# A change to a kernel

A Trainium2 kernel in Tile. Each change is traced through the code before it is run; then its result is given, and at the end why.

## The inputs

From the reference program:

~~~python
D_MODEL = 1024
BATCH = 1
SEQ = 1024
DEPTH = 1
DEC_BATCH = 8
DEC_SEQ = 4
PAST_LEN = 256
PAGE_SIZE = 128
SB_HEADS = 8
SB_HEAD_DIM = D_MODEL // 16
SB_DIM = SB_HEADS * SB_HEAD_DIM
SB_Q_BLOCK = 128
SB_BIAS_LO = -7.0
SB_BIAS_HI = -5.0
GDN_HEADS = 4
GDN_HEAD_DIM = D_MODEL // 8
GDN_DIM = GDN_HEADS * GDN_HEAD_DIM
CONV_WIDTH = 4
CONV_DIM = 3 * GDN_DIM
GDN_CHUNK = 64
D_FF = 4 * D_MODEL
NORM_EPS = 1e-6
L2_EPS = 1e-6
IN_SPLITS = (SB_DIM, SB_DIM, SB_DIM, CONV_DIM, GDN_DIM, GDN_HEADS, GDN_HEADS, D_MODEL, D_MODEL)
IN_DIM = sum(IN_SPLITS)
kernel_name = "stickbreak_gdn_parallel_hybrid_step"
F32 = jnp.float32
~~~

The reference program's inputs, by name, type and shape:

~~~text
x_prompt: float32 [1, 1024, 1024]
x_sample: float32 [8, 4, 1024]
cache_k: float32 [1, 20, 128, 8, 64]
cache_v: float32 [1, 20, 128, 8, 64]
page_table: int32 [8, 2]
state_conv: float32 [1, 8, 3, 1536]
state_ssm: float32 [1, 8, 4, 128, 128]
norm_mix_w: float32 [1, 1024]
w_in: float32 [1, 1024, 5640]
sb_bias: float32 [1, 8]
conv_w: float32 [1, 4, 1536]
a_log: float32 [1, 4]
dt_bias: float32 [1, 4]
gdn_norm_w: float32 [1, 128]
w_pa: float32 [1, 512, 1024]
w_pb: float32 [1, 512, 1024]
w_o: float32 [1, 1024, 1024]
norm_mlp_w: float32 [1, 1024]
w_up: float32 [1, 1024, 4096]
w_down: float32 [1, 4096, 1024]
norm_final_w: float32 [1024]
~~~

## The kernel

This version passes the check below. Parts that the changes do not touch are left out, as marked.

~~~python
from contextlib import ExitStack
import concourse.bass as bass
import concourse.tile as tile
from concourse import mybir
from concourse.masks import make_identity
from concourse._compat import with_exitstack
F32 = mybir.dt.float32
F32R = mybir.dt.float32r
I32 = mybir.dt.int32
I64 = mybir.dt.int64
AF = mybir.ActivationFunctionType
ALU = mybir.AluOpType
AX = mybir.AxisListType
PSUM = bass.MemoryType.PSUM
DRAM = bass.MemoryType.DRAM
P = 128
D = 1024
NP = 1024
NS = 32
T = NP + NS
NSEQ = 8
NQ = 4
CH = [(0, 384), (384, 384), (768, 288)]
CX = [(0, 256), (256, 256), (512, 256), (768, 288)]
KT = D // P
FF = 4096
NH = 8
HD = 64
GH = 4
NC = NP // P
EPS = 1e-6
L2_EPS = 1e-6
@with_exitstack
def hybrid_step(ctx, tc, x_prompt, x_sample, cache_k, cache_v, page_table, state_conv, state_ssm,
# ... lines 35 to 39 left out
    V, S_, G, PE, SY = nc.vector, nc.scalar, nc.gpsimd, nc.tensor, nc.sync
    def pool(name, bufs=1, stack=ctx, side=None, space=None):
        kw = {} if space is None else {"space": space}
        if side is not None:
            kw["side"] = side
        return stack.enter_context(tc.tile_pool(name=name, bufs=bufs, reuse_waits="tile", **kw))
# ... lines 46 to 50 left out
    dr = ctx.enter_context(tc.tile_pool(name="dr", bufs=1, space=DRAM))
# ... lines 52 to 55 left out
    def dtile(name, f=False):
        if f:
            return psf.tile([P, 512], F32, tag="f", name=name)
        return psd.tile([P, 512], F32, tag="d", name=name)
    def gtile(name):
        return psg.tile([P, 512], F32, tag="g", name=name)
    def ttile(name):
        return pst.tile([P, 512], F32, tag="t", name=name)
# ... lines 64 to 67 left out
    nrow = sp.tile([8, P], F32, name="nrow", bufs=1)
    SY.dma_start(nrow, norm_mix_w.rearrange("o (k p) -> (o k) p", p=P))
    vrow = sp.tile([P, P], F32, name="vrow", bufs=1)
# ... lines 71 to 76 left out
    for t in range(9):
        xn = sp.tile([P, D], F32, tag="xn", name=f"xn{t}", bufs=9)
# ... lines 79 to 81 left out
    ident = cst.tile([P, P], F32, name="ident")
    make_identity(nc, ident)
    ones = cst.tile([P, P], F32, name="ones")
    V.memset(ones, 1.0)
    powc = cst.tile([P, 2], F32, name="powc")
    V.memset(powc[:, 0:1], -0.5)
    V.memset(powc[:, 1:2], 0.5)
    def tr(out, in_, k=P):
        PE.transpose(out, in_, ident[:k, :k])
    def rpow(out, in_, which, n):
        G.tensor_tensor(out, in_, powc[: out.shape[0], which:which + 1].to_broadcast([out.shape[0], n]), op=ALU.pow)
    wq = [None]
    def load_w(src, name, wp=wpool):
        st = wp.tile([P, 8, P], F32, tag="wst", name=f"ws_{name}", bufs=1)
# ... lines 96 to 98 left out
        hi = wp.tile([P, 8, P], F32R, tag="wh", name=f"wh_{name}")
        lo = wp.tile([P, 8, P], F32R, tag="wl", name=f"wl_{name}")
# ... lines 101 to 107 left out
    def dense(pt, wh, wl, xh, xl, n):
        nk = len(wh)
        for k in range(nk):
            PE.matmul(pt[:, :n], lhsT=wh[k], rhs=xh[k], start=(k == 0), stop=False)
            PE.matmul(pt[:, :n], lhsT=wh[k], rhs=xl[k], start=False, stop=False)
            PE.matmul(pt[:, :n], lhsT=wl[k], rhs=xh[k], start=False, stop=(k == nk - 1))
    def spill(name):
        if dbg is not None and name in dbg:
            return dbg[name]
        return dr.tile([KT, P, T], F32, name=name)
    xT_d, o_d, x1_d = spill("xT_d"), spill("o_d"), spill("x1_d")
    gA_d, gB_d = spill("gA_d"), spill("gB_d")
    z_d = dr.tile([GH, P, NP], F32, name="z_d")
    q_d = dr.tile([4, P, NP], F32, name="q_d")
    k_d = dr.tile([4, P, NP], F32, name="k_d")
    v_d = dr.tile([4, P, NC, P], F32, name="v_d")
    cg_d = dr.tile([GH, NC, P], F32, name="cg_d")
    ms_d = dr.tile([GH, 4, NC, 32, 32], F32, name="ms_d")
    tv_d = dr.tile([GH, 4, NC, 32, 32], F32, name="tv_d")
    nps = gtile("nps")
    tr(nps[:, :8], nrow, 8)
    nmw = cst.tile([P, 8], F32, name="nmw")
# ... lines 130 to 132 left out
    vec = cst.tile([P, P], F32, name="vec")
    V.tensor_copy(vec, vps[:, :P])
    mlw = vec[:, 8:16]
    def cwv(j, i):
        c = 16 + 12 * j + i
        return vec[:, c:c + 1]
    gnw = vec[:, 64:65]
    R = keep.tile([P, T], F32, name="R")
    rstd = cst.tile([P, 9], F32, name="rstd")
    sst_ = cst.tile([P, 9], F32, name="sst_")
    us = keep.tile([P, 12, NSEQ, 7], F32, name="us")
    cvs = keep.tile([P, 12, 27], F32, name="cvs")
    zs = keep.tile([P, GH, NS], F32, name="zs")
    gsm = keep.tile([NS, 1, GH], F32, name="gsm")
    bsm = keep.tile([NS, 1, GH], F32, name="bsm")
    qsT = keep.tile([P, 4, NS], F32, name="qsT")
    ksT = keep.tile([P, 4, NS], F32, name="ksT")
    vsT = keep.tile([P, 4, NS], F32, name="vsT")
    m84 = keep.tile([P, 8], F32, name="m84")
    blk = keep.tile([P, 32, 4], F32, name="blk")
    lblk = keep.tile([P, P], F32, name="lblk")
    ublk = keep.tile([P, P], F32, name="ublk")
# ... lines 155 to 159 left out
    for c in (3, 2, 1, 0):
        xhc[c] = xp.tile([P, KT, CX[c][1]], F32R, name=f"xh{c}")
        xlc[c] = xp.tile([P, KT, CX[c][1]], F32R, name=f"xl{c}")
# ... lines 163 to 165 left out
    def token_sum(t):
        n = P if t < 8 else NS
        junk = sp.tile([P, D], F32, tag="junk", name=f"junk{t}", bufs=1)
        S_.activation(junk[:n], xns[t][:n], AF.Square, accum_out=sst_[:n, t:t + 1])
        V.tensor_scalar(sst_[:n, t:t + 1], sst_[:n, t:t + 1], 1.0 / D, EPS, op0=ALU.mult, op1=ALU.add)
    def finish_r(t):
        n = P if t < 8 else NS
        rpow(rstd[:n, t:t + 1], sst_[:n, t:t + 1], 0, 1)
        dg = sp.tile([P, P], F32, tag="dg", name=f"dg{t}")
        V.tensor_scalar(dg[:n, :n], ident[:n, :n], rstd[:n, t:t + 1], None, op0=ALU.mult)
        prb = gtile(f"prb{t}")
        PE.matmul(prb[:, :n], lhsT=ones[:n, :], rhs=dg[:n, :n], start=True, stop=True)
        V.tensor_copy(R[:, t * P:t * P + n], prb[:, :n])
    for t in range(9):
# ... lines 180 to 182 left out
        xw = sp.tile([P, KT, P], F32, tag="xw", name=f"xw{t}")
        xs = sp.tile([P, KT, P], F32, tag="xs", name=f"xs{t}")
# ... lines 185 to 206 left out
    scp = sp.tile([24, 1536], F32, name="scp", bufs=1)
# ... lines 208 to 212 left out
    sctx.close()
    def proj(jobs, f=False, wp=wpool, ws=None):
        if ws is None:
            ws = [load_w(winv[:, :, col:col + P], name, wp) for col, name, _ in jobs]
        for c, (o, n) in enumerate(CX):
            for (wh, wl), (_, name, evac) in zip(ws, jobs):
                pt = dtile(f"pd_{name}_{c}", f)
                dense(pt, [wh[:, k] for k in range(KT)], [wl[:, k] for k in range(KT)],
                      [xhc[c][:, k] for k in range(KT)], [xlc[c][:, k] for k in range(KT)], n)
                evac(c, o, n, pt)
    gw = pool("gw", stack=gctx, side="right")
    gk = pool("gk", stack=gctx, side="right")
    lmask = gk.tile([P, P], F32, name="lmask")
# ... lines 226 to 228 left out
    sel4 = gk.tile([P, P], F32, name="sel4")
    idm = gk.tile([P, 32], F32, name="idm")
    V.tensor_reduce(idm, ident.rearrange("p (a i) -> p i a", i=32), axis=AX.X, op=ALU.add)
    V.tensor_copy(sel4.rearrange("p (a i) -> p a i", i=32), idm.unsqueeze(1).to_broadcast([P, 4, 32]))
    triu = gk.tile([P, P], F32, name="triu")
    V.memset(triu, 1.0)
    G.affine_select(triu, triu, pattern=[[1, P]], compare_op=ALU.is_ge, fill=0.0, base=0, channel_multiplier=-1)
    alr = cst.tile([P, GH], F32, name="alr")
    dtr = cst.tile([P, GH], F32, name="dtr")
# ... lines 238 to 241 left out
    abn = gk.tile([P, NC, 8], F32, name="abn")
    abs_ = gk.tile([NS, 8], F32, name="abs_")
    gn = gk.tile([P, NC, GH], F32, name="gn")
    beta = gk.tile([P, NC, GH], F32, name="beta")
    cg = gk.tile([P, NC, GH], F32, name="cg")
    ecg = gk.tile([P, NC, GH], F32, name="ecg")
    ncg = gk.tile([P, NC, GH], F32, name="ncg")
    egl = gk.tile([P, NC, GH], F32, name="egl")
    egc = gk.tile([P, NC, GH], F32, name="egc")
    def gates(a_in, b_in, g_out, beta_out, shp, name):
        n = shp[0]
        xx = gk.tile(shp, F32, name=f"xx{name}")
        V.tensor_tensor(xx, a_in, dtr[:n].unsqueeze(1).to_broadcast(shp), op=ALU.add)
        ax = gk.tile(shp, F32, name=f"ax{name}")
        S_.activation(ax, xx, AF.Abs)
        S_.activation(ax, ax, AF.Exp, scale=-1.0)
        S_.activation(ax, ax, AF.Ln, bias=1.0)
        V.scalar_tensor_tensor(xx.rearrange("p a b -> p (a b)"), xx.rearrange("p a b -> p (a b)"), 0.0,
                               ax.rearrange("p a b -> p (a b)"), op0=ALU.max, op1=ALU.add)
        V.tensor_tensor(g_out, xx, alr[:n].unsqueeze(1).to_broadcast(shp), op=ALU.mult)
        S_.activation(beta_out, b_in, AF.Sigmoid)
    def decays():
        abT = gk.tile([8, NP], F32, tag="t32", name="abT")
        abT2 = gk.tile([8, NS], F32, name="abT2")
        wabr = gk.tile([P, KT, 8], F32, tag="ob", name="wabr")
        nc.scalar.dma_start(wabr, winv[:, :, 3584:3592])
        wab = gk.tile([P, KT, 40], F32R, tag="tv", name="wab")
# ... lines 269 to 271 left out
        for c, (o, n) in enumerate(CX):
# ... lines 273 to 276 left out
            ab2 = gk.tile([8, 384], F32, tag="x2", name=f"ab2{c}")
# ... lines 278 to 308 left out
        cgT = gk.tile([32, P], F32, tag="jk", name="cgT")
        V.tensor_copy(cgT, pct[0:32, 0:P])
        SY.dma_start(cg_d.rearrange("h c p -> c h p"), cgT)
    def conv_job(i, name):
        up = uc.tile([P, NP + 3], F32, tag="up", name=f"up{name}", bufs=2)
        V.memset(up[:, 0:3], 0.0)
        cv = uc.tile([P, NP], F32, tag="cv", name=f"cv{name}", bufs=3)
# ... lines 316 to 329 left out
    def z_job(h):
        z = zp.tile([P, T], F32, tag="zz", name=f"z{h}")
        def evac(c, o, n, pt):
            V.tensor_tensor(z[:, o:o + n], pt[:, :n], R[:, o:o + n], op=ALU.mult)
            if c == 3:
                S_.activation(z, z, AF.Silu)
                G.tensor_copy(zs[:, h, :], z[:, NP:T])
                SY.dma_start(z_d[h], z[:, 0:NP])
        return 3072 + h * P, f"z{h}", evac
    def tr8(src, name, mk=ttile):
        ts_ = []
        for hf in range(2):
            pt = mk(f"t8_{name}_{hf}")
            for c in range(4):
                tr(pt[:, c * P:(c + 1) * P], src[:, (hf * 4 + c) * P:(hf * 4 + c + 1) * P])
            ts_.append(pt)
        return ts_
    def c8(ap):
        return ap.rearrange("p (c f) -> p c f", f=P)
    def odd(ap):
        return ap.rearrange("p (a b f) -> p a b f", b=2, f=32)[:, :, 1, :]
    def gdn_head(h):
# ... lines 352 to 360 left out
        jk_ = gk.tile([P, P], F32, tag="jk", name=f"jk{h}")
        rs_ = gk.tile([P, 64], F32, tag="rs_", name=f"rs_{h}")
        for i, (src, tag) in enumerate(((kT, "ms"), (qT, "tv"))):
            sq = gk.tile([P, NP], F32, tag=tag, name=f"sq{i}{h}")
            S_.activation(sq, src, AF.Square)
            for hf in range(2):
                sqt = gk.tile([P, 512], F32, tag="x2", name=f"sqt{i}{h}{hf}")
# ... lines 368 to 372 left out
        kn = gk.tile([P, NP], F32, tag="kn", name=f"kn{h}")
        sk = gk.tile([P, NC], F32, tag="sk", name=f"sk{h}", bufs=2)
        rq2 = gk.tile([P, NC], F32, tag="rq2", name=f"rq2{h}", bufs=2)
# ... lines 376 to 381 left out
        rk2 = gk.tile([P, NC], F32, tag="rk2", name=f"rk2{h}", bufs=2)
        V.reciprocal(rk2, sk)
        rk = gk.tile([P, NC], F32, tag="rk", name=f"rk{h}", bufs=2)
        rpow(rk, rk2, 1, NC)
        s1 = gk.tile([P, NC], F32, tag="s1", name=f"s1{h}", bufs=2)
        s2 = gk.tile([P, NC], F32, tag="s2", name=f"s2{h}", bufs=2)
        s3 = gk.tile([P, NC], F32, tag="s3", name=f"s3{h}", bufs=2)
# ... lines 389 to 392 left out
        E1 = gk.tile([P, NP], F32, tag="E1", name=f"E1{h}", bufs=2)
        E2 = gk.tile([P, NP], F32, tag="E2", name=f"E2{h}", bufs=2)
# ... lines 395 to 418 left out
        M, AT = E1, E2
        ms = gk.tile([32, 32, 32], F32, tag="ms", name=f"ms{h}")
        tv = gk.tile([32, 32, 32], F32, tag="tv", name=f"tv{h}")
# ... lines 422 to 428 left out
        for k in range(31):
            nr = 31 - k
            ob = gk.tile([32, 256], F32, tag="ob", name=f"ob{h}_{k}")
# ... lines 432 to 436 left out
        t32 = gk.tile([P, NP], F32, tag="t32", name=f"t32{h}")
# ... lines 438 to 441 left out
        vb = gk.tile([P, NP], F32, tag="vb", name=f"vb{h}")
# ... lines 443 to 445 left out
        qe = gk.tile([P, NP], F32, tag="cgb", name=f"cgb{h}")
# ... lines 447 to 449 left out
        U = gk.tile([P, NP], F32, tag="U", name=f"U{h}")
        V.transpose(U, t32)
        nw = gk.tile([P, NP], F32, tag="nw", name=f"nw{h}")
        cs_ = [slice(c * P, (c + 1) * P) for c in range(NC)]
        ml = gk.tile([P, NC, P], F32, tag="ms", name=f"ml{h}")
        V.tensor_tensor(ml, c8(M), lmask.unsqueeze(1).to_broadcast([P, NC, P]), op=ALU.mult)
        xf = gk.tile([P, NP], F32, tag="tv", name=f"xf{h}")
# ... lines 457 to 465 left out
        tz = gk.tile([32, NC, 32], F32, tag="ob", name=f"tz{h}")
# ... lines 467 to 472 left out
        x2 = gk.tile([64, 512], F32, tag="x2", name=f"x2{h}")
# ... lines 474 to 479 left out
        for hf in range(2):
            hs = slice(hf * 512, (hf + 1) * 512)
            p5 = gtile(f"wt{h}_{hf}")
            for i in range(4):
                c = hf * 4 + i
                kb = gk.tile([P, P], F32, tag="kb", name=f"kb{h}_{c}", bufs=2)
# ... lines 486 to 489 left out
        f_ = gk.tile([P, NC], F32, tag="f_", name=f"f{h}", bufs=2)
        st = None
        for c in range(NC):
# ... lines 493 to 497 left out
            y2 = gk.tile([P, P], F32, tag="y2", name=f"y2{h}_{c}", bufs=2)
            V.tensor_scalar(y2, p6[:, 0:P], egc[:, c, h:h + 1], None, op0=ALU.mult)
            yv = gk.tile([P, P], F32, tag="yv", name=f"yv{h}_{c}", bufs=2)
# ... lines 501 to 503 left out
            sn = gk.tile([P, P], F32, tag="st", name=f"st{h}_{c}", bufs=2)
# ... lines 505 to 516 left out
        zl = gk.tile([P, NP], F32, tag="cgb", name=f"zl{h}")
# ... lines 518 to 544 left out
    ms8 = dk.tile([P, NSEQ, NSEQ, 4], F32, name="ms8")
# ... lines 546 to 548 left out
    sst = dk.tile([P, NSEQ, GH, P], F32, name="sst")
    for s in range(NSEQ):
        SY.dma_start(sst[:, s], state_ssm[0, s].rearrange("h k v -> k h v"))
    cs = dk.tile([P, 12, NS], F32, name="cs")
    csv = cs.rearrange("p i (s t) -> p i s t", s=8)
    ct = dk.tile([P, 12, NS], F32, name="ct")
# ... lines 555 to 562 left out
    for b in range(3):
# ... lines 564 to 566 left out
        cvo = dk.tile([27, 512], F32, tag="cvo", name=f"cvo{b}")
# ... lines 568 to 575 left out
    for i, src in enumerate((qd, kd, vd)):
        tr(ptn[:, i * P:(i + 1) * P], src)
    qkv = dk.tile([P, 3 * P], F32, name="dqkv")
    S_.activation(qkv, ptn[:, 0:3 * P], AF.Copy)
    knd = qkv[:, P:2 * P]
    sq2 = dk.tile([P, 2, P], F32, name="dsq2")
    V.tensor_tensor(sq2.rearrange("p a b -> p (a b)"), qkv[:, 0:2 * P], qkv[:, 0:2 * P], op=ALU.mult)
    dss = dk.tile([P, 2], F32, name="dss")
    V.tensor_reduce(dss, sq2, axis=AX.X, op=ALU.add)
    V.tensor_scalar(dss, dss, L2_EPS, None, op0=ALU.add)
    drq2 = dk.tile([P, 1], F32, name="drq2")
    V.tensor_scalar(drq2, dss[:, 0:1], float(P), None, op0=ALU.mult)
    V.reciprocal(drq2, drq2)
    drk2 = dk.tile([P, 1], F32, name="drk2")
    V.reciprocal(drk2, dss[:, 1:2])
    drk = dk.tile([P, 1], F32, name="drk")
    rpow(drk, drk2, 1, 1)
    dg_ = dk.tile([P, 1], F32, name="dg_")
    db_ = dk.tile([P, 1], F32, name="db_")
# ... lines 595 to 597 left out
    gb = dk.tile([P, P], F32, name="dgb")
# ... lines 599 to 604 left out
    dcg = dk.tile([P, 2], F32, name="dcg")
    V.tensor_copy(dcg, pcd[:, 160:162])
    egb = dk.tile([P, 32], F32, name="egb")
    S_.activation(egb, pcd[:, P:P + 32], AF.Exp)
    dE = dk.tile([P, P], F32, name="dE")
# ... lines 610 to 612 left out
    dE1 = dk.tile([P, P], F32, name="dE1")
    V.tensor_tensor(dE1, dE, lblk, op=ALU.mult)
    V.tensor_tensor(dE, dE, ublk, op=ALU.mult)
    decg = dk.tile([P, 1], F32, name="decg")
    S_.activation(decg, dcg[:, 0:1], AF.Exp)
    degc = dk.tile([P, 1], F32, name="degc")
    V.tensor_tensor(degc, dcg[:, 1:2], dcg[:, 0:1], op=ALU.subtract)
    S_.activation(degc, degc, AF.Exp)
    ds1 = dk.tile([P, 1], F32, name="ds1")
    ds2 = dk.tile([P, 1], F32, name="ds2")
    ds3 = dk.tile([P, 1], F32, name="ds3")
# ... lines 624 to 629 left out
    dM = dk.tile([P, P], F32, name="dM")
    V.scalar_tensor_tensor(dM, pkk[:, 0:P], ds2, dE1, op0=ALU.mult, op1=ALU.mult)
    dA = dk.tile([P, P], F32, name="dA")
# ... lines 633 to 635 left out
    dMT = dk.tile([P, P], F32, name="dMT")
    V.tensor_copy(dMT, pmt[:, 0:P])
    pks = gtile("dks")
    for i, i0 in enumerate((4, 0)):
        kz = dk.tile([P, GH, NSEQ, NS], F32, tag="big", name=f"kz{i}")
# ... lines 641 to 646 left out
    dr_ = dk.tile([P, P], F32, name="dr_")
    V.tensor_scalar(dr_, qkv[:, 2 * P:3 * P], ds1, None, op0=ALU.mult)
    V.scalar_tensor_tensor(dr_, pks[:, 0:P], ds3, dr_, op0=ALU.mult, op1=ALU.add)
    dqs = dk.tile([P, P], F32, name="dqs")
    V.tensor_scalar(dqs, pks[:, P:2 * P], decg, None, op0=ALU.mult)
    dy = dr_
    for it in range(3):
        py = gtile(f"dy{it}")
        PE.matmul(py[:, 0:P], lhsT=dMT, rhs=dy, start=True, stop=True)
        dy = dk.tile([P, P], F32, tag="dyt", name=f"dyt{it}", bufs=2)
# ... lines 657 to 659 left out
    don = dk.tile([P, P], F32, name="don")
    V.tensor_tensor(don, pod[:, 0:P], dqs, op=ALU.add)
    dj = dk.tile([P, P], F32, name="dj")
    df = dk.tile([P, 1], F32, name="df")
# ... lines 664 to 672 left out
    dot = dk.tile([P, GH, NS], F32, name="dot")
# ... lines 674 to 676 left out
    dkp = dk.tile([P, P], F32, name="dkp")
    V.tensor_scalar(dkp, knd, degc, None, op0=ALU.mult)
    vexp = dk.tile([P, NSEQ, P], F32, tag="big", name="vexp")
# ... lines 680 to 695 left out
    sbb = cst.tile([P, NH], F32, name="sbb")
    nc.scalar.dma_start(sbb, sb_bias.to_broadcast([P, NH]))
    for p in range(4):
        for nm, col, keep_s in (("q", 0, qsT), ("k", 512, ksT), ("v", 1024, vsT)):
            f = fk.tile([P, T], F32, tag="ft", name=f"{nm}f{p}", bufs=3)
            def ev(c, o, n, pt, f=f):
                with tc.high_priority():
                    V.tensor_tensor(f[:, o:o + n], pt[:, :n], R[:, o:o + n], op=ALU.mult)
# ... lines 704 to 707 left out
            if nm != "q":
                nt = fk.tile([P, NP], F32, tag="ft", name=f"nt{nm}{p}", bufs=3)
# ... lines 710 to 715 left out
    idx = bk.tile([P, 16], I32, name="idx")
    nc.scalar.dma_start(idx, page_table.rearrange("s g -> (s g)").unsqueeze(0).to_broadcast([P, 16]))
    rowi = bk.tile([P, 16], I32, name="rowi")
    G.iota(rowi, pattern=[[0, 16]], base=0, channel_multiplier=1)
    V.tensor_scalar(idx, idx, P, None, op0=ALU.mult)
# ... lines 721 to 723 left out
    brow = bk.tile([P, 1], F32, name="brow")
    t48 = bk.tile([P, 8], F32, name="t48")
    V.tensor_tensor(t48, sbb, m84, op=ALU.mult)
    V.tensor_reduce(brow, t48, axis=AX.X, op=ALU.add)
    mnew = bk.tile([P, 4], F32, name="mnew")
    V.tensor_reduce(mnew, lblk.rearrange("p (b t) -> p t b", t=4), axis=AX.X, op=ALU.add)
    m4 = bk.tile([P, 4], F32, name="m4")
    V.tensor_reduce(m4, ident.rearrange("p (b t) -> p t b", t=4), axis=AX.X, op=ALU.add)
    sgrp = bk.tile([P, 4], F32, name="sgrp")
# ... lines 733 to 735 left out
    sel = bk.tile([P, 4, 4], F32, name="sel")
# ... lines 737 to 739 left out
    for nm, srcT, pt, dst in (("k", ksT, pns[0], nk_sample), ("v", vsT, pns[1], nv_sample)):
        for p in range(4):
            tr(pt[0:NS, p * P:(p + 1) * P], srcT[:, p, :])
        t_ = bk.tile([NS, 512], F32, name=f"{nm}s_nat")
# ... lines 744 to 747 left out
    qbd = bk.tile([P, NSEQ, 4, 8, 4], F32, name="qbd")
# ... lines 749 to 753 left out
    osT = bk.tile([P, 4, NS], F32, name="osT")
    vgs = {}
    for g in range(2):
        psc = ttile(f"dsc{g}")
        kts = []
        for s4 in range(4):
            s = 4 * g + s4
            kg = bk.tile([P, 2, 512], F32, tag="kg", name=f"kg{s}", bufs=2)
            for pg in range(2):
                G.indirect_dma_start(kg[:, pg, :], None, ckf, bass.IndirectOffsetOnAxis(ap=idx[:, 2 * s + pg:2 * s + pg + 1], axis=0))
            kt = bk.tile([P, 4, 260], F32, tag="kts", name=f"kts{s}", bufs=6)
# ... lines 765 to 772 left out
        for s4 in range(4):
            s = 4 * g + s4
            vgs[s] = vk.tile([P, 2, 512], F32, tag="vg", name=f"vg{s}", bufs=4)
# ... lines 776 to 782 left out
        ds_ = bk.tile([P, n], F32, tag="ds", name=f"ds{g}", bufs=2)
        S_.activation(ds_, psc[:, 0:n], AF.Sigmoid, bias=brow, scale=HD ** -0.5)
        V.tensor_tensor(ds_[:, 256:260], ds_[:, 256:260], mnew, op=ALU.mult)
        da = bk.tile([P, n], F32, tag="da", name=f"da{g}")
        V.tensor_scalar(da, ds_, -1.0, 1.0, op0=ALU.mult, op1=ALU.add)
        dp = bk.tile([P, n], F32, tag="dp", name=f"dp{g}")
# ... lines 789 to 791 left out
        wx = bk.tile([P, 8, 4], F32, tag="wx", name=f"wx{g}")
# ... lines 793 to 799 left out
        dw = bk.tile([P, 2, P], F32, tag="dw", name=f"dw{g}")
        S_.activation(dw.rearrange("p a b -> p (a b)"), pw[:, 0:2 * P], AF.Copy)
        dwn = bk.tile([32, P], F32, tag="dwn", name=f"dwn{g}")
# ... lines 803 to 811 left out
        om = bk.tile([P, 8, HD], F32, tag="om", name=f"om{g}")
# ... lines 813 to 822 left out
    def attn_load(hh):
        p, a = hh // 2, hh % 2
        rs = slice(64 * a, 64 * a + 64)
        qs = ak.tile([P, NP], F32R, tag="qs", name=f"qs{hh}")
        kh = ak.tile([P, NP], F32R, tag="kh", name=f"kh{hh}")
        kl = ak.tile([P, NP], F32R, tag="kl", name=f"kl{hh}")
        def load2(src, name):
            t_ = ak.tile([P, NP], F32, tag="qd", name=f"{name}{hh}", bufs=1)
            for r in range(2):
                SY.dma_start(t_[64 * r:64 * r + 64], src[p, rs])
            return t_
# ... lines 834 to 840 left out
    def weights(hh, i, qs, kh, kl):
        n = P * (i + 1)
        qsl = slice(i * P, n)
        s = ak.tile([P, NP], F32, tag="s", name=f"s{hh}_{i}", bufs=6)
# ... lines 845 to 852 left out
        am = ak.tile([P, NP], F32, tag="am", name=f"am{hh}_{i}", bufs=2)
        G.tensor_scalar(am[:, :n], s[:, :n], -1.0, 1.0, op0=ALU.mult, op1=ALU.add)
        pr = ak.tile([P, NP], F32, tag="pr", name=f"pr{hh}_{i}")
# ... lines 856 to 859 left out
        wt = ak.tile([P, NP], F32, tag="wt", name=f"wt{hh}_{i}", bufs=2)
# ... lines 861 to 867 left out
    def load_v(p):
        vn = ak.tile([P, NC, P], F32, tag="vn", name=f"vn{p}", bufs=2)
        SY.dma_start(vn, v_d[p])
        return vn
    def attn_head(hh, vn):
# ... lines 873 to 875 left out
        oT = ak.tile([P, NC // 2, P], F32, tag="oT", name=f"oT{hh}")
# ... lines 877 to 905 left out
    for j in range(KT):
        for b, gd in ((0, gA_d), (1, gB_d)):
            last = j == KT - 1 and b == 1
            gt = R if last else fk.tile([P, T], F32, tag="ft", name=f"gt{b}_{j}", bufs=3)
            def ev(c, o, n, pt, gt=gt):
                with tc.high_priority():
                    V.tensor_tensor(gt[:, o:o + n], pt[:, :n], R[:, o:o + n], op=ALU.mult)
# ... lines 913 to 916 left out
    ofb0 = zp.tile([P, 4, 256], F32, tag="zz", name="ofb0")
# ... lines 918 to 921 left out
    oah3 = oa3.tile([P, T], F32R, name="oah3")
    oal3 = oa3.tile([P, T], F32R, name="oal3")
    tbp = pool("tbp", stack=tbctx)
    z2p = pool("z2p", stack=tbctx)
    ofs = oa3.tile([P, NS], F32, name="ofs")
# ... lines 927 to 932 left out
    def dense4(pt, w_, jj, xh_, xl_, n):
        cs_ = slice(jj * P, (jj + 1) * P)
        dense(pt, [w_[0][:, k, cs_] for k in range(4)], [w_[1][:, k, cs_] for k in range(4)], xh_, xl_, n)
    tbs = [tbp.tile([P, T], F32, name=f"tb{j}") for j in range(KT)]
# ... lines 937 to 939 left out
    def ob_tiles(c):
        obh[c] = obp.tile([P, 4, CX[c][1]], F32R, name=f"obh{c}")
        obl[c] = obp.tile([P, 4, CX[c][1]], F32R, name=f"obl{c}")
# ... lines 943 to 947 left out
    for c, (o, n) in enumerate(CX):
        if c == 0:
            continue
        for k in range(4):
            st = obp.tile([P, 288], F32, tag="of", name=f"ofb{c}{k}", bufs=3)
# ... lines 953 to 976 left out
    for k in range(2):
        st = (zp if k == 0 else z2p).tile([P, T], F32, tag="zz", name=f"ofa{k}")
# ... lines 979 to 991 left out
    for k in range(3):
        oh = oap.tile([P, T], F32R, name=f"oah{k}")
        ol = oap.tile([P, T], F32R, name=f"oal{k}")
        if k == 2:
            st = oap.tile([P, T], F32, name="ofa2")
# ... lines 997 to 1000 left out
        V.tensor_tensor(ol, st, oh.bitcast(F32), op=ALU.subtract)
# ... lines 1002 to 1004 left out
    for jp in range(4):
        wa = load_w(wpav[:, :, jp * 256:(jp + 1) * 256], f"pa{jp}")
        for jj in range(2):
            j = 2 * jp + jj
            mh = mp.tile([P, T], F32R, name=f"mh{j}")
            ml_ = mp.tile([P, T], F32R, name=f"ml{j}")
            ga = gap.tile([P, T], F32, tag="ga", name=f"ga{j}")
# ... lines 1012 to 1029 left out
    HN = T // 2
    QN = T // 4
# ... lines 1032 to 1043 left out
    h_d = dr.tile([FF // P, P, T], F32, name="h_d")
    NPL = 3
    hc_d = dr.tile([FF // P // 2 - NPL, 7, P, HN], F32, name="hc_d")
    def by_group(ap, g):
        return ap.rearrange("p (h g n) -> p g h n", h=2, g=2)[:, g]
    def split(src, hi, lo):
        S_.activation(hi, src, AF.Copy)
        V.tensor_tensor(lo, src, hi.bitcast(F32), op=ALU.subtract)
    def load_8(src, name):
        wh = wop.tile([P, 8, P], F32R, tag="wh", name=f"wh_{name}")
        wl = wop.tile([P, 8, P], F32R, tag="wl", name=f"wl_{name}")
        for q in range(2):
            qs_ = slice(4 * q, 4 * q + 4)
            st = wop.tile([P, 4, P], F32, tag="wst", name=f"ws_{name}{q}")
            SY.dma_start(st, src[:, qs_, :])
            with tc.high_priority():
                split(st, wh[:, qs_], wl[:, qs_])
        return [wh[:, k] for k in range(KT)], [wl[:, k] for k in range(KT)]
    sqa = [None, None]
    xks = {}
    def out_proj(g):
        sqa[g] = nrm.tile([P, 2, QN], F32, tag="sqa", name=f"sqa{g}")
        for j in range(KT):
            wh, wl = load_8(wov[:, :, j * P:(j + 1) * P], f"wo{g}{j}")
            xr = tp.tile([P, 2, QN], F32, tag="xr", name=f"xr{g}{j}", bufs=3)
# ... lines 1069 to 1078 left out
            if (g, kk) not in xks:
                xks[g, kk] = xkp.tile([P, 2, 2, 2, QN], F32, tag="xk", name=f"xk{g}{kk}")
# ... lines 1081 to 1083 left out
            else:
                sq = tp.tile([P, 2, QN], F32, tag="sq", name=f"sq{g}{j}")
                S_.activation(sq, xr, AF.Square)
                V.tensor_tensor(sqa[g], sqa[g], sq, op=ALU.add)
    TN = QN // 3
    Xh, Xl = [[None] * 8, [None] * 8], [[None] * 8, [None] * 8]
    def blocks(g):
        for i in range(8 - g):
            Xh[g][i] = xg[g].tile([P, 4, QN], F32R, name=f"Xh{g}{i}")
            Xl[g][i] = xg[g].tile([P, 4, QN], F32R, name=f"Xl{g}{i}")
    def norm(g):
# ... lines 1095 to 1098 left out
        rs2 = nrm.tile([P, 6], F32, name=f"rs2{g}")
        R2 = nrm.tile([P, 2, QN], F32, tag="R2", name=f"R2{g}")
        with tc.high_priority():
            V.tensor_scalar(rs2[:TN], pss[:TN, 0:6], 1.0 / D, EPS, op0=ALU.mult, op1=ALU.add)
            rpow(rs2[:TN], rs2[:TN], 0, 6)
            for h in range(2):
                prb = gtile(f"pr2{g}{h}")
                for i in range(3):
                    dg = nrm.tile([P, TN], F32, tag="dg2", name=f"dg2{g}{h}{i}", bufs=2)
# ... lines 1108 to 1110 left out
        for kk in range(2):
# ... lines 1112 to 1116 left out
            x11, x12, x21, x22 = xk[:, :, 0, 0], xk[:, :, 0, 1], xk[:, :, 1, 0], xk[:, :, 1, 1]
            def put(i, src):
                ks_ = slice(2 * kk, 2 * kk + 2)
                split(src, Xh[g][i][:, ks_], Xl[g][i][:, ks_])
# ... lines 1121 to 1133 left out
    NF = FF // P // 2
    mk4 = [lambda n_: dtile(n_), lambda n_: dtile(n_, True), gtile, ttile]
    bank = [0]
    def next_bank(name):
        bank[0] += 1
        return mk4[bank[0] % 4](name)
    def up_plain(f, g):
        wh, wl = load_8(wuv[:, :, f * P:(f + 1) * P], f"up{f}")
        t = up_.tile([P, 7, QN], F32, tag="t", name=f"tp{f}{g}")[:, 0:2]
        for h, (i, ii) in enumerate(((0, 1), (7, 6))):
            pt = next_bank(f"pu{f}{g}_{h}")
            dense(pt, wh, wl, [Xh[g][i][:, k] for k in range(4)] + [Xh[g][ii][:, k] for k in range(4)],
                  [Xl[g][i][:, k] for k in range(4)] + [Xl[g][ii][:, k] for k in range(4)], QN)
            S_.activation(t[:, h], pt[:, :QN], AF.Relu)
        S_.activation(t, t, AF.Square)
        SY.dma_start(by_group(h_d[f], g), t)
    def up_weights(f):
        a = wop.tile([P, 8, P], F32, tag="wh", name=f"ua{f}")
        b = wop.tile([P, 8, P], F32, tag="wl", name=f"ub{f}")
        SY.dma_start(a, wuv[:, :, f * P:(f + 1) * P])
        SY.dma_start(b, wuv[:, :, (f + NF) * P:(f + NF + 1) * P])
        s1 = u7b.tile([P, 4, P], F32, tag="us1", name=f"us1{f}")
        out = []
        def put(src):
            i = len(out)
            up = u7b if i < 3 else u7a
            hi = up.tile([P, 4, P], F32R, tag=f"uh{i}", name=f"uh{f}_{i}")
            lo = up.tile([P, 4, P], F32R, tag=f"ul{i}", name=f"ul{f}_{i}")
            split(src, hi, lo)
            out.append(([hi[:, k] for k in range(4)], [lo[:, k] for k in range(4)]))
        a11, a12, a21, a22 = a[:, 0:4], a[:, 4:8], b[:, 0:4], b[:, 4:8]
        put(a11)
        put(a12)
        V.tensor_tensor(s1, a21, a22, op=ALU.add)
        V.tensor_tensor(a21, a11, a21, op=ALU.subtract)
        V.tensor_tensor(a11, s1, a11, op=ALU.subtract)
        put(a11)
        put(a21)
        put(s1)
        put(a22)
        V.tensor_tensor(a12, a12, a11, op=ALU.subtract)
        put(a12)
        return out
    def up_products(w7, f, g):
# ... lines 1178 to 1183 left out
        t = up_.tile([P, 7, QN], F32, tag="t", name=f"t{f}{g}")
        u1, u2 = t[:, 2], t[:, 5]
        S_.activation(u1, p1, AF.Copy)
        with tc.high_priority():
            V.tensor_tensor(t[:, 0], p2, u1, op=ALU.add)
            V.tensor_tensor(u1, p6, u1, op=ALU.add)
# ... lines 1190 to 1195 left out
        for r in range(2):
            S_.activation(rows[r], rows[r], AF.Relu)
            S_.activation(rows[r], rows[r], AF.Square)
            if f < NPL:
                SY.dma_start(by_group(h_d[f + NF * r], g), rows[r])
        if f >= NPL:
            V.tensor_tensor(t[:, 4], t[:, 3], t[:, 0], op=ALU.subtract)
            V.tensor_tensor(t[:, 3], t[:, 6], t[:, 3], op=ALU.subtract)
            V.tensor_tensor(t[:, 2], t[:, 6], t[:, 4], op=ALU.subtract)
            V.tensor_tensor(t[:, 5], t[:, 2], t[:, 1], op=ALU.subtract)
            SY.dma_start(hc_d[f - NPL, :, :, g * QN:(g + 1) * QN].rearrange("i p n -> p i n"), t)
    out_proj(0)
    blocks(0)
# ... lines 1209 to 1211 left out
    mctx.close()
    uctx = ExitStack()
    xg[1] = pool("xg1", stack=xg_ctx[1], side="right")
    blocks(1)
    up_ = pool("up_", 2, stack=uctx, side="right")
    u7b = pool("u7b", stack=uctx, side="right")
    norm(1)
    for f in range(NPL):
        up_plain(f, 0)
        up_plain(f + NF, 0)
    kxctx.close()
    u7a = pool("u7a", stack=uctx)
    for f in range(NPL, NF):
        w7 = up_weights(f)
        for g in range(2):
            up_products(w7, f, g)
        if f < 2 * NPL:
            up_products(up_weights(f - NPL), f - NPL, 1)
    uctx.close()
    xg_ctx[1].close()
    woctx.close()
    xg_ctx[0].close()
    nctx.close()
    fctx, mxctx, rwctx = ExitStack(), ExitStack(), ExitStack()
    h2 = pool("h2", 12, stack=fctx)
    w2 = pool("w2", 8, stack=fctx)
    fp = pool("fp", stack=fctx)
    acp = pool("acp", stack=mxctx)
    rw = pool("rw", 5, stack=rwctx, side="right")
    wdf = w_down[0].rearrange("(f p) n -> f p n", p=P)
    HJ = KT // 2
    HD2 = D // 2
    def split2(tl):
        S_.activation(tl[:, 0], tl[:, 1].bitcast(F32), AF.Copy)
        V.tensor_tensor(tl[:, 1], tl[:, 1].bitcast(F32), tl[:, 0].bitcast(F32), op=ALU.subtract)
    def load_h(src, name):
        tl = h2.tile([P, 2, HN], F32R, tag="h", name=name)
        SY.dma_start(tl[:, 1].bitcast(F32), src)
        split2(tl)
        return tl
    PARTS = {"a11": (0, 0), "a21": (0, 1), "a22": (1, 1), "a12": (1, 0)}
    def load_part(q, f, nm):
        r, c = PARTS[nm]
        return SY.dma_start(q[nm], wdf[f + NF * r, :, c * HD2:(c + 1) * HD2])
    def quarters(f):
        return {nm: rw.tile([P, HD2], F32, tag=nm, name=f"{nm}_{f}") for nm in ("a11", "a21", "s1", "a22", "a12")}
    def weight_part(q, f, i):
        if i == 1:
            V.tensor_tensor(q["s1"], q["a21"], q["a22"], op=ALU.add)
        elif i == 2:
            V.tensor_tensor(q["a21"], q["a11"], q["a21"], op=ALU.subtract)
            V.tensor_tensor(q["a11"], q["s1"], q["a11"], op=ALU.subtract)
        elif i == 3:
            V.tensor_tensor(q["a12"], q["a12"], q["a11"], op=ALU.subtract)
        src = q[("a11", "a12", "a11", "a21", "s1", "a22", "a12")[i]]
        tl = w2.tile([P, 2, HD2], F32R, tag="w", name=f"w{f}_{i}")
        S_.activation(tl[:, 0], src, AF.Copy)
        V.tensor_tensor(tl[:, 1], src, tl[:, 0].bitcast(F32), op=ALU.subtract)
        return tl
    ys = [None] * KT
    acc = {}
    def half(ap, h):
        return ap[:, h * HN:(h + 1) * HN]
    def targets(i, j):
        if i == 1:
            return half(ys[j], 0)
        if i == 6:
            return half(ys[j], 1)
        if i == 5:
            return half(ys[j + HJ], 0)
        return acc[i, j]
    def combine(i, j):
        def add(out, x):
            V.tensor_tensor(out, out, x, op=ALU.add)
        if i == 1:
            add(half(ys[j], 0), acc[0, j])
        elif i == 2:
            add(acc[2, j], acc[0, j])
        elif i == 3:
            add(acc[3, j], acc[2, j])
            add(half(ys[j + HJ], 0), acc[3, j])
            add(half(ys[j + HJ], 1), acc[3, j])
        elif i == 4:
            add(half(ys[j + HJ], 1), acc[4, j])
            add(acc[2, j], acc[4, j])
            add(half(ys[j], 1), acc[2, j])
    groups = [list(range(3, 7)), list(range(7, 11)), list(range(11, 16))]
    for gi, fs in enumerate(groups):
        qs2 = [quarters(f) for f in fs]
        for q, f in zip(qs2, fs):
            mark = load_part(q, f, "a11")
        for i in range(7):
            with tc.issue_after(mark.ins):
                hs = [load_h(hc_d[f - NPL, i], f"hc{f}_{i}") for f in fs]
            if i == 0:
                for nm in ("a21", "a22", "a12"):
                    for q, f in zip(qs2, fs):
                        mk_ = load_part(q, f, nm)
                    if nm == "a22" and gi == 0:
                        mark = mk_
            ws = [weight_part(q, f, i) for q, f in zip(qs2, fs)]
            if gi == 0 and i == 1:
                for j in range(KT):
                    ys[j] = fp.tile([P, T], F32, name=f"y{j}")
                    SY.dma_start(ys[j], x1_d[j])
            for j in range(HJ):
                if gi == 0 and i in (0, 2, 3, 4):
                    acc[i, j] = acp.tile([P, HN], F32, name=f"acc{i}_{j}")
                cs_ = slice(j * P, (j + 1) * P)
                for n in range(2):
                    ns_ = slice(n * QN, (n + 1) * QN)
                    pt = next_bank(f"pw{gi}{i}_{j}{n}")
                    dense(pt, [w[:, 0, cs_] for w in ws], [w[:, 1, cs_] for w in ws], [h[:, 0, ns_] for h in hs],
                          [h[:, 1, ns_] for h in hs], QN)
                    dst = targets(i, j)[:, ns_]
                    with tc.high_priority():
                        if gi == 0 and i in (0, 2, 3, 4):
                            S_.activation(dst, pt[:, :QN], AF.Copy)
                        elif i == 5:
                            V.tensor_tensor(dst, dst, pt[:, :QN], op=ALU.subtract)
                        else:
                            V.tensor_tensor(dst, pt[:, :QN], dst, op=ALU.add)
                if gi == len(groups) - 1:
                    combine(i, j)
    mxctx.close()
    rwctx.close()
    wlp = pool("wlp", stack=fctx, side="right")
    lp = pool("lp", 3, stack=fctx)
    fl = list(range(NPL)) + list(range(NF, NF + NPL))
    wd = [wlp.tile([P, 2, D], F32R, name=f"wd{f}") for f in fl]
    hid = [[], []]
    for c in range(2):
        for i, f in enumerate(fl):
            cs_ = slice(c * HD2, (c + 1) * HD2)
            st = wlp.tile([P, HD2], F32, tag="wst", name=f"wds{f}_{c}", bufs=3)
            SY.dma_start(st, wdf[f, :, cs_])
            S_.activation(wd[i][:, 0, cs_], st, AF.Copy)
            V.tensor_tensor(wd[i][:, 1, cs_], st, wd[i][:, 0, cs_].bitcast(F32), op=ALU.subtract)
            if c == 0:
                hid[0].append(load_h(half(h_d[f], 0), f"hp{f}_0"))
    hid[1] = [load_h(half(h_d[f], 1), f"hp{f}_1") for f in fl]
    sa = lp.tile([P, T], F32, name="sa", bufs=1)
    sl = lp.tile([P, T], F32, name="sl", bufs=1)
    stages = [[0, 1], [2, 3], [4, 5], [6, 7, 8]]
    bk2 = [lambda n_: dtile(n_), lambda n_: dtile(n_, True)]
    for c, tiles in enumerate(stages):
        o, o2 = c * QN, c % 2 * QN
        for j in range(KT):
            cs_ = slice(j * P, (j + 1) * P)
            pt = bk2[j % 2](f"pv{c}_{j}")
            hs = hid[c // 2]
            dense(pt, [w[:, 0, cs_] for w in wd], [w[:, 1, cs_] for w in wd], [h[:, 0, o2:o2 + QN] for h in hs],
                  [h[:, 1, o2:o2 + QN] for h in hs], QN)
            yv_ = ys[j][:, o:o + QN]
            with tc.high_priority():
                V.tensor_tensor(yv_, pt[:, :QN], yv_, op=ALU.add)
            if j == 0:
                S_.activation(sa[:, o:o + QN], yv_, AF.Square)
            else:
                sb_ = lp.tile([P, QN], F32, tag="sb", name=f"sb{c}_{j}") if j < KT - 1 else sl[:, o:o + QN]
                S_.activation(sb_, yv_, AF.Square)
                if j < KT - 1:
                    V.tensor_tensor(sa[:, o:o + QN], sa[:, o:o + QN], sb_, op=ALU.add)
            S_.activation(yv_, yv_, AF.Copy, scale=vec[:, 65 + j:66 + j])
        pf = bk2[0](f"pf{c}")
        fr = lp.tile([P, 3], F32, tag="fr", name=f"fr{c}", bufs=2)
        V.memset(fr, 1.0)
        m = len(tiles)
        for i, t in enumerate(tiles):
            n = P if t < 8 else NS
            PE.matmul(pf[:n, i:i + 1], lhsT=sa[:, t * P:t * P + n], rhs=ones[:, 0:1], start=True, stop=False)
            PE.matmul(pf[:n, i:i + 1], lhsT=sl[:, t * P:t * P + n], rhs=ones[:, 0:1], start=False, stop=True)
# ... lines 1384 to 1387 left out
        for i, t in enumerate(tiles):
            n = P if t < 8 else NS
            fo = lp.tile([P, D], F32, tag="fo", name=f"fo{t}")
            for hf in range(2):
                pt = (gtile, ttile)[hf](f"fin{t}_{hf}") if i < 2 else dtile(f"fin{t}_{hf}", hf == 1)
                for j in range(4):
                    tr(pt[:n, j * P:(j + 1) * P], ys[4 * hf + j][:, t * P:t * P + n])
                if hf == 0:
                    S_.activation(fo[:n, 0:512], pt[:n], AF.Copy, scale=fr[:n, i:i + 1])
                else:
                    V.tensor_scalar(fo[:n, 512:1024], pt[:n], fr[:n, i:i + 1], None, op0=ALU.mult)
            SY.dma_start(y_prompt[0, t * P:t * P + P, :] if t < 8 else y_sample.rearrange("s t d -> (s t) d"), fo[:n])
    fctx.close()
_INS = ['x_prompt', 'x_sample', 'cache_k', 'cache_v', 'page_table', 'state_conv', 'state_ssm', 'norm_mix_w', 'w_in',
        'sb_bias', 'conv_w', 'a_log', 'dt_bias', 'gdn_norm_w', 'w_pa', 'w_pb', 'w_o', 'norm_mlp_w', 'w_up', 'w_down',
        'norm_final_w']
_OUTS = [(1, 1024, 1024), (8, 4, 1024), (1, 1, 8, 128, 8, 64), (1, 1, 8, 128, 8, 64), (1, 8, 4, 8, 64), (1, 8, 4, 8, 64),
         (1, 1, 3, 1536), (1, 8, 3, 1536), (1, 1, 4, 128, 128), (1, 8, 4, 128, 128)]
def kernel(**inputs):
    import numpy as _np
    import concourse.bacc as _bacc
    from concourse.bass_utils import run_bass_kernel_spmd as _run
    nc = _bacc.Bacc("TRN2", target_bir_lowering=False, num_devices=1)
    arrays, args = {}, []
    for name in _INS:
        a = _np.ascontiguousarray(inputs[name])
        arrays[f"in_{name}_dram"] = a
        args.append(nc.dram_tensor(f"in_{name}_dram", a.shape, mybir.dt.from_np(a.dtype), kind="ExternalInput").ap())
    for i, shape in enumerate(_OUTS):
        args.append(nc.dram_tensor(f"out_{i}_dram", shape, F32, kind="ExternalOutput").ap())
    with tile.TileContext(nc, schedule_with_timeline_sim=True) as tc:
        hybrid_step(tc, *args)
    r = _run(nc, [arrays], core_ids=[0])
    return tuple(r.results[0][f"out_{i}_dram"] for i in range(len(_OUTS)))
~~~

## The check

Each version is built for the chip and then run in the instruction-level simulator with its race detector on. The run must end, and the outputs must be finite and agree with the reference within bounds. A version can fail by a data race, a semaphore race, a deadlock, NaN or inf, wrong values, a read of memory that it has not written, or a refusal by the build. The simulator fills memory that was never written with NaN and refuses most reads of bytes that still belong to an earlier tile. Tile gives a tile its slot at its first write; tiles of one tag take their slots in the order in which the code first writes them, while other ready work may be reordered; a deadlock over slots is found when the kernel is built. The race detector takes semaphore waits and drains, with what follows from them, as order. Queue order serves between TensorE's matmuls and transposes, except in the row-tile case below; on another engine it does not order a compute instruction's write after an earlier compute instruction's read, whatever the distance. It also counts as data races, when nothing orders them, two engines on one PSUM bank and 32-partition quadrant, reads included; two matmuls from different row tiles of one tiling mode into one bank and quadrant; and two Pool instructions in which different Q7 cores both read or both write the same 16 partitions, the cores being counted from each operand's start partition. A wait on an engine's compute instruction covers its earlier compute instructions. Most reads of SBUF or PSUM bytes last written under another tensor's name are refused, padding included.

## Change 1, to the kernel above

~~~diff
--- before.py
+++ after.py
@@ -1241,15 +1241,16 @@
     wdf = w_down[0].rearrange("(f p) n -> f p n", p=P)
     HJ = KT // 2
     HD2 = D // 2
+    hq = [None]
     def split2(tl):
         S_.activation(tl[:, 0], tl[:, 1].bitcast(F32), AF.Copy)
         V.tensor_tensor(tl[:, 1], tl[:, 1].bitcast(F32), tl[:, 0].bitcast(F32), op=ALU.subtract)
     def load_h(src, name):
         tl = h2.tile([P, 2, HN], F32R, tag="h", name=name)
-        SY.dma_start(tl[:, 1].bitcast(F32), src)
+        hq[0] = SY.dma_start(tl[:, 1].bitcast(F32), src)
         split2(tl)
         return tl
-    PARTS = {"a11": (0, 0), "a21": (0, 1), "a22": (1, 1), "a12": (1, 0)}
+    PARTS = {"a11": (0, 0), "a12": (1, 0), "a21": (0, 1), "a22": (1, 1)}
     def load_part(q, f, nm):
         r, c = PARTS[nm]
         return SY.dma_start(q[nm], wdf[f + NF * r, :, c * HD2:(c + 1) * HD2])
@@ -1295,25 +1296,37 @@
             add(half(ys[j + HJ], 1), acc[4, j])
             add(acc[2, j], acc[4, j])
             add(half(ys[j], 1), acc[2, j])
+    YLOAD = {1: (0, 0), 3: (HJ, 0), 4: (0, 1), 6: (HJ, 1)}
+    last_q = [None]
+    def queued(load):
+        with ExitStack() as st:
+            if last_q[0] is not None:
+                st.enter_context(tc.issue_after(last_q[0].ins))
+            r = load()
+        last_q[0] = hq[0] if isinstance(r, bass.AP) or not hasattr(r, "ins") else r
+        return r
     groups = [list(range(3, 7)), list(range(7, 11)), list(range(11, 16))]
     for gi, fs in enumerate(groups):
         qs2 = [quarters(f) for f in fs]
-        for q, f in zip(qs2, fs):
-            mark = load_part(q, f, "a11")
+        if gi:
+            for q, f in zip(qs2, fs):
+                for nm in PARTS:
+                    load_part(q, f, nm)
         for i in range(7):
-            with tc.issue_after(mark.ins):
-                hs = [load_h(hc_d[f - NPL, i], f"hc{f}_{i}") for f in fs]
-            if i == 0:
-                for nm in ("a21", "a22", "a12"):
-                    for q, f in zip(qs2, fs):
-                        mk_ = load_part(q, f, nm)
-                    if nm == "a22" and gi == 0:
-                        mark = mk_
+            hs, ws = [None] * len(fs), [None] * len(fs)
+            for n, (q, f) in enumerate(zip(qs2, fs)):
+                if gi == 0 and i < 3:
+                    for nm in (("a11",), ("a12",), ("a21", "a22"))[i]:
+                        queued(lambda: load_part(q, f, nm))
+            for n, f in enumerate(fs):
+                hs[n] = queued(lambda: load_h(hc_d[f - NPL, i], f"hc{f}_{i}")) if gi == 0 else load_h(hc_d[f - NPL, i], f"hc{f}_{i}")
             ws = [weight_part(q, f, i) for q, f in zip(qs2, fs)]
-            if gi == 0 and i == 1:
-                for j in range(KT):
-                    ys[j] = fp.tile([P, T], F32, name=f"y{j}")
-                    SY.dma_start(ys[j], x1_d[j])
+            if gi == 0 and i == 0:
+                ys[:] = [fp.tile([P, T], F32, name=f"y{j}") for j in range(KT)]
+            if gi == 0 and i in YLOAD:
+                j0, h = YLOAD[i]
+                for j in range(j0, j0 + HJ):
+                    queued(lambda: SY.dma_start(half(ys[j], h), half(x1_d[j], h)))
             for j in range(HJ):
                 if gi == 0 and i in (0, 2, 3, 4):
                     acc[i, j] = acp.tile([P, HN], F32, name=f"acc{i}_{j}")
~~~

### Trace

1. The diff, hunk by hunk.
   - Hunk 1a adds the list `hq`. `load_h` now stores its DMA handle in `hq[0]`. The buffer is `h2` tag "h" (12 slots of [P, 2, 528]).
   - Hunk 1b reorders `PARTS` to a11, a12, a21, a22. The values are unchanged.
   - Hunk 2a adds `YLOAD`, `last_q` and `queued`, which puts SP DMAs behind the previous one through `tc.issue_after`.
   - Hunk 2b: the up-front a11 loads and the a21/a22/a12 loads at `i == 0` go. Groups 1 and 2 load all four parts before the loop. Group 0 loads a11 at i=0, a12 at i=1, a21 and a22 at i=2. The buffers are `rw` tags "a11", "a12", "a21", "a22", 5 slots each.
   - Hunk 2c: the `hs` loads are chained in group 0 and free in the others.
   - Hunk 2d: the `ys` tiles are created at i=0 and filled in halves at i = 1, 3, 4, 6, from `x1_d`.

2. `PARTS` order. `load_part` looks up by name: `r, c = PARTS[nm]`. a12 is still (1, 0), a21 still (0, 1). Only the iteration order in `for nm in PARTS` depends on position, and each of the four tags has its own slots. No address changes.

3. The `queued` helper. Does `last_q[0]` always hold an object with `.ins`? For `load_part` and the `ys` lambda, the result is that of `SY.dma_start`. The removed code used `mark.ins` on the same kind of result, so it has the attribute and is stored. For `load_h` the result is the tile `tl`; the test `isinstance(r, bass.AP) or not hasattr(r, "ins")` then selects `hq[0]`, which is the DMA handle just stored. The first call sees `None` and enters no context. The lambdas run immediately, so late binding of `q`, `f`, `nm`, `j` is harmless.

4. Can the SP chain deadlock over slots? Group 0 has 4 values of f. The order is 4 a11, 4 h (i=0), 4 a12, 4 h (i=1), 4 y halves, 8 a21/a22, 4 h (i=2), 4 h (i=3), and so on. "h" has 12 slots, so the loads of i=3 wait for the release of the tiles of i=0. Those are read by the matmuls of i=0, which need a11, the h tiles and `acc[0, j]`, all ahead in the chain. The matmuls of i=0 depend on nothing later in the chain, so this part has no cycle.

5. The `ys` halves. The first use of each half in group 0 is in `targets`: i=1 gives half 0 of `ys[j]`, j in 0..3, and `YLOAD[1] = (0, 0)` writes it before the j loop. i=5 gives half 0 of `ys[j + 4]`, and `YLOAD[3] = (HJ, 0)` writes it at i=3. i=6 gives half 1 of `ys[j]`, and `YLOAD[4] = (0, 1)` writes it at i=4. Half 1 of `ys[4..7]` is loaded at i=6 and is first touched by `combine(3, j)` in group 2. The widths are 528 of 1056 columns on both sides. All reads come after a write of the same bytes.

6. Which engine touches `acc` is unchanged: `if gi == 0 and i in (0, 2, 3, 4)` still writes by ScalarE copy. The variable `n` from `enumerate` is overwritten by `for n in range(2)`, and nothing reads the old value.

7. The weight parts are the moved writes. For each i in group 0, which parts does `weight_part` read, and are they written by then?
   - The loader is `for nm in (("a11",), ("a12",), ("a21", "a22"))[i]`, run when `i < 3`.
   - i=0, f=3: a11 is loaded. `weight_part(q, f, 0)` takes `src = q["a11"]`. Written.
   - i=1, f=3: a12 is loaded. `weight_part(q, f, 1)` takes `src = q["a12"]`, which is written. Before that, the branch `if i == 1:` runs `V.tensor_tensor(q["s1"], q["a21"], q["a22"], op=ALU.add)`.
   - At that point the only writes traced for this `q` are a11 and a12. a21 and a22 get their DMAs at i=2, one trip later.

8. Does some line close this? `weight_part` lies between the two hunks and is not altered, so the sum stays under `i == 1`. `quarters(f)` only calls `rw.tile` and writes nothing. The removed block `for nm in ("a21", "a22", "a12")` at `i == 0` was what wrote a21 and a22 before the sum; nothing replaces it for gi=0. The prefetch `for nm in PARTS` sits under `if gi:` and is skipped for gi=0. The dependency tracking follows traced order, so the later DMA becomes a write after this read and cannot supply its data. The issue edges order only SP instructions, all in the same direction.

9. What the read meets. Tile gives a slot at the first write. `a21_3` and `a22_3` have no write when the add reads them, so the read is of tiles that no instruction has written. `rw` is newly opened and this is its first generation, so no earlier tile of the tag can stand in. Whatever those bytes hold, they are either never written or left by another pool's tensor. This happens for f = 3, 4, 5, 6, on every schedule.

10. A middle trip and the last group. At i=2, the DMAs write a21 and a22. Then `a21 = a11 - a21` is right, and `a11 = s1 - a11` uses the bad s1. i=4 splits s1 itself, and i=3 and i=6 follow from a11, a21 and a12. For gi=1 and gi=2 all four parts are loaded before i=0, so the sum at i=1 reads loaded data. In those groups the part loads reuse slots by tag: 4 + 4 + 5 tiles over 5 slots wait for earlier readers, in code order. The fault is confined to group 0.

11. Space. No tile shape, `bufs` or pool changes. The `ys` tiles are the same eight, in the same `fp` pool.

12. Weighing. Steps 3 to 6 leave the chain, the slots and the y halves sound. Step 7 finds a certain fault: the VectorE add at gi=0, i=1 reads `q["a21"]` and `q["a22"]` before their first write. NaN or wrong values would only follow if that read were let through, and a build refusal of an unallocated read would be the same fault named earlier. The forecast is a read of memory never written.

Verdict before the run: it reads memory that it has not written, or goes out of bounds (chance of passing: 2 in 100).

### Result

The version read memory that it had not written, or went out of bounds.

~~~text
RuntimeError: Attempt to read data for sbuf tensor a21_3_16787 (id: 1646) accessed memory that's potentially conflicting with
  - Xl14_12542 (line 1093, id: 1301)
~~~

## Trying a fix

Step 7 names the fault. The message's `a21_3` is its tile for f=3, read in group 0 at i=1; `Xl14` (line 1093) is the old occupant, as step 9 foresaw. The sum must follow both loads: at i=2, where `s1` is first used, keeping the staged loads.

~~~diff
--- before.py
+++ after.py
@@ -1258,7 +1258,6 @@
         return {nm: rw.tile([P, HD2], F32, tag=nm, name=f"{nm}_{f}") for nm in ("a11", "a21", "s1", "a22", "a12")}
     def weight_part(q, f, i):
-        if i == 1:
+        if i == 2:
             V.tensor_tensor(q["s1"], q["a21"], q["a22"], op=ALU.add)
-        elif i == 2:
             V.tensor_tensor(q["a21"], q["a11"], q["a21"], op=ALU.subtract)
             V.tensor_tensor(q["a11"], q["s1"], q["a11"], op=ALU.subtract)
~~~

At i=2 both parts are loaded before the sum, which still precedes the in-place write of `a21`; the first use of `s1` follows it. All groups keep the same arithmetic, and no slot count or space total changes. The first writes of `s1` come one trip later, still before their readers. The remaining risk is a fault hidden so far in the DMA chain, the split y loads or the slot order, which looks small. Chance of passing: 88 in 100.

The patched version passed the check.

The run confirms that moving the sum behind the loads cures the fault for the simulator; the patched version was not run on a chip. No added wait quiets the check: the sum now reads loaded parts. Group 0 keeps its staged loads. Given up is the earlier place of the sum in groups 1 and 2 too, where all parts are loaded before the loop. By the code, loading a21 and a22 together with a12 at i=1 in group 0 would also put both loads before the sum; that variant was not run.

## Why change 1 failed

The rule that decides the case comes with the check: a version can fail by a read of memory that it has not written, and most reads of SBUF or PSUM bytes last written under another tensor's name are refused. Tile takes its dependencies in traced order, so a load traced after a read cannot supply it.

In the first kernel the same add stood under `i == 1`, protected by `for nm in ("a21", "a22", "a12")` at `i == 0`.

A chip would be harmed too (not run). By the code the add takes leftover data, which enters s1, then a11 and a12, and so the down projection.

The trace in hindsight. The forecast was right. Step 7 decided it, by walking group 0 trip by trip and setting the parts loaded against the parts that `weight_part` reads. Step 9 left two cases open, bytes never written and bytes "left by another pool's tensor"; the run settled it for the second. The recount holds: 4 values of f in group 0, 12 "h" slots so that the loads of i=3 wait on the tiles of i=0, halves of 528 columns, and groups of 4, 4 and 5 over 5 slots. One detail is loose: step 4 lists `acc[0, j]` among the needs of the matmuls of i=0, but they write PSUM, and `acc[0, j]` is filled afterwards by the ScalarE copy, with no DMA; the absence of a cycle is not touched by this. Step 3 rests partly on a guess, since the class of a tile is not printed. The patched version passed with the helper and the SP chain of step 4 unchanged, and with the y halves of step 5 as the change made them.

To carry over. When a change delays the loads of operands that are combined in stages, list for each trip which operands the combining step reads, intermediate sums included, and check that each load is traced before that read. Do this separately for a first group that has its own load schedule.
